# A change to a kernel

A Trainium2 kernel in raw Bass. Each change is traced through the code before it is run; then its result is given, and at the end why.

## The inputs

From the reference program:

~~~python
D_MODEL = 1024
BATCH = 1
SEQ = 256
DEPTH = 2
N_A = DEPTH // 2
N_B = DEPTH - N_A
N_DENSE = (DEPTH + 1) // 2
N_MOE = DEPTH // 2
N_MEM = 256
M_HEADS = 4
M_HEAD_DIM = 64
M_W = M_HEADS * M_HEAD_DIM
A_HEADS = 4
A_QK_DIM = 96
A_V_DIM = 192
A_CHUNK = 64
A_QK_W = A_HEADS * A_QK_DIM
A_V_W = A_HEADS * A_V_DIM
A_IN = 2 * A_QK_W + 2 * A_V_W + 2 * A_HEADS + M_W
MIX_A = A_V_W + M_W
B_HEADS = 6
Q_LORA = 384
KV_LORA = 256
QK_NOPE = 128
QK_ROPE = 64
V_HEAD = 128
B_QK_HEAD = QK_NOPE + QK_ROPE
B_IN = Q_LORA + M_W
MIX_B = B_HEADS * V_HEAD + M_W
ROPE_THETA = 10000.0
Q_BLOCK = 128
D_FF = 3584
N_EXPERTS = 8
TOP_K = 2
EPS = 1e-6
kernel_name = "yoco_mlstm_mla_memory_moe_block"
~~~

The reference program's inputs, by name, type and shape:

~~~text
x: float32 [1, 256, 1024]
mem: float32 [1, 256, 1024]
positions: int32 [1, 256]
a_norm: float32 [1, 1024]
a_w_in: float32 [1, 1024, 2568]
a_gate_bias: float32 [1, 8]
a_head_norm: float32 [1, 768]
a_w_out: float32 [1, 1024, 1024]
b_norm: float32 [1, 1024]
b_w_in: float32 [1, 1024, 640]
b_q_a_norm: float32 [1, 384]
b_w_uq: float32 [1, 384, 1152]
b_q_head_norm: float32 [1, 192]
b_w_out: float32 [1, 1024, 1024]
kv_norm: float32 [1024]
w_dkv: float32 [1024, 320]
kv_a_norm: float32 [256]
w_ukv: float32 [256, 1536]
k_head_norm: float32 [192]
mem_norm: float32 [2, 1024]
mem_w_kv: float32 [2, 1024, 512]
mem_q_norm: float32 [2, 64]
mem_k_norm: float32 [2, 64]
ffn_norm: float32 [2, 1024]
dense_w_gate_up: float32 [1, 1024, 7168]
dense_w_down: float32 [1, 3584, 1024]
moe_router: float32 [1, 1024, 8]
moe_w_gate_up: float32 [1, 8, 1024, 7168]
moe_w_down: float32 [1, 8, 3584, 1024]
~~~

## The kernel

This version passes the check below. Parts that the changes do not touch are left out, as marked.

~~~python
from contextlib import ExitStack
import numpy as np
import concourse.bass as bass
from concourse import mybir
ALU = mybir.AluOpType
ACT = mybir.ActivationFunctionType
AX = mybir.AxisListType
F32 = mybir.dt.float32
FR = mybir.dt.float32r
I32 = mybir.dt.int32
U32 = mybir.dt.uint32
P = 128
# ... lines 13 to 19 left out
def build(nc, T, out):
    SEQ, D = T["x"].shape[1:]
    NT = SEQ // P
# ... lines 23 to 37 left out
    FF = T["dense_w_down"].shape[1]
# ... lines 39 to 52 left out
    HD = D // 2
# ... lines 54 to 60 left out
    FB = 2 * P
    NB = FF // FB
    PER = 3 * NB
    W = 2 * FB
    FFN = [("gu", 0, 0), ("gu", 0, 1)]
    for b in range(1, NB):
        FFN += [("gu", b, 0), ("gu", b, 1), ("dn", b - 1, 0)]
    FFN.append(("dn", NB - 1, 0))
    assert NB % 2 == 0 and PER % SLOTS == 0 and PER % CUTS == 0 and len(FFN) == PER
# ... lines 70 to 77 left out
    def expert_parts(gu, dn, b, q):
        if q < 4:
            return [(cols(gu, g * FF + b * EB, g * FF + (b + 1) * EB)[:, 2 * q:2 * q + 2, :], slice(0, 2),
                     slice(g * EB, (g + 1) * EB)) for g in range(2)]
        f = 4 * b + 2 * (q - 4)
        return [(rows(dn)[:, f + kk:f + kk + 1, :], slice(kk, kk + 1), slice(0, D)) for kk in range(2)]
    def gu_item(b):
        return max(3 * b - 1, 0)
    def dn_item(b):
        return min(3 * b + 4, PER - 1)
    def ffn_parts(gu, dn, n):
        kind, b, h = FFN[n]
        if kind == "gu":
            return [(cols(gu, g * FF + b * FB, g * FF + (b + 1) * FB)[:, h * KH:(h + 1) * KH, :],
                     KH, slice(0, KH), slice(g * FB, (g + 1) * FB)) for g in range(2)]
        return [(rows(dn)[:, 2 * b + kk:2 * b + kk + 1, :], 2, slice(kk, kk + 1), slice(0, D)) for kk in range(2)]
    FFN0 = len(stream)
# ... lines 95 to 115 left out
    with ExitStack() as ctx:
# ... lines 117 to 119 left out
        def S(name):
            if name not in sems:
                sems[name] = ctx.enter_context(nc.semaphore(name))
            return sems[name]
        PS = ctx.enter_context(nc.psum_tensor("PS", [P, 8, 512], F32))
# ... lines 125 to 129 left out
        hhi = sb("hhi", [P, 2, SEQ], FR)
# ... lines 131 to 148 left out
        before = sb("before", [P, P])
# ... lines 150 to 182 left out
        def carve(at, *shape):
            n = int(np.prod(shape))
            v = arena[:, at:at + n]
            if len(shape) == 1:
                return v
            names = "abcd"[:len(shape)]
            return v.rearrange(f"p ({' '.join(names)}) -> p {' '.join(names)}",
                               **{c: s for c, s in zip(names, shape)})
        xflat = xn[:, :, :].rearrange("p a b -> p (a b)")
        tflat = xT[:, :, :].rearrange("p a b -> p (a b)")
        memS = tflat.rearrange("p (t d) -> p t d", t=NT)
        mqS = tflat[:, 0:512].rearrange("p (t n) -> p t n", t=NT)
        mqT = tflat[:, 512:1024].rearrange("p (a s) -> p a s", a=2)
        A0 = 4096
        grow = arena[0:NG, A0:A0 + P]
        qN = carve(A0, NT, aqw)
        kN = carve(A0 + NT * aqw, NT, aqw)
        og = carve(A0, NT, avw)
        qT = carve(5632, AH, SEQ)
        kT = carve(6656, AH, SEQ)
        VW = AV + 1
        v1 = carve(7680, NT, AH, VW)
        kS = carve(9224, NT, MW)
        gS = carve(9736, NT, 2 * AH)
        gat = xflat[0:AH, 0:8 * SEQ].rearrange("p (a b) -> p a b", a=8)
        gi, gf, gt, glf, gG, ga, gM, gone = (gat[:, r] for r in range(8))
        gm, gem = gf, gt
        gneg_hi, gneg_lo = gatr[0:AH, 3], gatr[0:AH, 7]
        gN = sb("gN", [P, 2, NT, AH])
        den = sb("den", [P, NT * AH])
        Dm = mix[:, :, :].rearrange("p a b -> p (a b)")[:, 0:AH * 384].rearrange("p (a b) -> p a b", a=AH)
        PmT = xflat[:, 0:AH * 384].rearrange("p (a b) -> p a b", a=AH)
        mP = xn[:, :, :].rearrange("p a (h m) -> p a h m", h=MH)
# ... lines 216 to 221 stand in the diff
        qF = carve(0, NT * BH, QKH)
        kTn = carve(2304, BH, SEQ)
        kTr = arena[0:ROPE, 3840:3840 + BH * SEQ].rearrange("p (h s) -> p h s", h=BH)
        kF = carve(5376, NT * BH, NOPE)
        kR = carve(6912, NT * BH, ROPE)
        zS = carve(7680, NT, KVL + ROPE)
        cqS = carve(8320, NT, QL)
        qR = xflat[:, 2 * D - NT * BH * ROPE:2 * D].rearrange("p (c n) -> p c n", n=ROPE)
        mqS1 = carve(9088, NT, MW)
        mqT1 = carve(9600, 2, SEQ)
        qTn = xT[:, 0:BH, :]
        qTr = xflat[0:ROPE, 0:BH * SEQ].rearrange("p (h s) -> p h s", h=BH)
        tmp = xflat[:, 0:NT * BH * ROPE].rearrange("p (c n) -> p c n", n=ROPE)
        krot = rot[:, 0:2].rearrange("p a t n -> p (a t n)").rearrange("p (t n) -> p t n", t=NT)
        sqF, ksq, qsq = xflat, arena[:, 2304:2304 + NT * BH * NOPE], carve(7680, NT, BH, QKH)
        vF = mix[:, :, 0:BH * VH].rearrange("p t (h b) -> p t h b", b=VH)
        Pb = carve(5376, BH, 384)
        PT = carve(0, BH, 384)
        o = 2 * NT * FB
        Sx = carve(o, NT, CAP); o += NT * CAP
        tok_f = carve(o, NT); o += NT
        gate, gate_next = carve(o, 1)[0:CAP], carve(o + 1, 1)[0:CAP]; o += 2
        xe_ = slice(0, CAP)
        NC = PASSES * NE
        iota = carve(o, CAP); o += CAP
        iotai = arena[:, o:o + CAP].bitcast(I32); o += CAP
        m8 = carve(o, NT, 8); o += NT * 8
        idxf = carve(o, NT, 8); o += NT * 8
        idx8 = arena[:, o:o + NT * 8].bitcast(U32).rearrange("p (a b) -> p a b", a=NT); o += NT * 8
        oh1 = carve(o, NT, NE); o += NT * NE
        oh2 = carve(o, NT, NE); o += NT * NE
        picked = carve(o, NT + 1, NE); o += (NT + 1) * NE
        first_slot = carve(o, CAP); o += CAP
# ... lines 255 to 306 left out
            t = tile[:, 0:groups(name)]
            if len(v.shape) == 4:
                t = t.rearrange("p (a b) -> p a b", a=v.shape[1])
            return t
        def sq_of(name):
            v = nview[name][0]
            n = int(np.prod(v.shape[1:]))
            if name in ("mq0", "mk0"):
                base = tflat[:, 1024:1024 + n]
            elif name == "mq1":
                base = xflat[:, 0:n]
            else:
                at = {"hm": 5632, "mk1": 5632 + NT * avw}[name]
                base = arena[:, at:at + n]
            if len(v.shape) == 4:
                return base.rearrange("p (a b c) -> p a b c", a=v.shape[1], b=v.shape[2])
            return base.rearrange("p (a b) -> p a b", a=v.shape[1])
        def bcast(ap, n):
            return bass.AP(ap.tensor, ap.offset, [list(d) for d in ap.ap] + [[0, n]])
        gcol = {}
        at = 0
        for name, n in (("a_norm", KD), ("b_norm", KD), ("kv_norm", KD), ("mem0", KD), ("mem1", KD), ("ffn0", KD),
                        ("ffn1", KD), ("head", avw // P), ("q_a", QL // P), ("kv_a", KVL // P),
                        ("memq0", 1), ("memq1", 1), ("memk0", 1), ("memk1", 1), ("kh", 1), ("qh", 1)):
            gcol[name] = at
            at += n
        assert at == NG
        block = ctx.enter_context(nc.Block())
        PLACED = [(half, t) for half in range(2) for t in range(NT)]
        KQT = [("k", rope, g) for rope in (False, True) for g in range(BH // 2)] + [("q", rope, g) for g in range(BH // 2) for rope in (False, True)]
        KQB = (4, 5, 6, 7, 4, 5, 2, 3, 6, 7, 4, 5)
        PTB = [6, 7, 3, 6, 7]
        X1B = (2, 3, 4, 5)
        def gu_bank(b):
# ... lines 341 to 346 stand in the diff
        def count(r, per_block, const):
            return const if r is None else r * (2 * per_block) + const
        def upto(i, per_expert, const):
            return i * per_expert + const
        def cut_item(b):
            return {0: [3], 1: [5]}.get(b, [n for n in (3 * b + 1, 3 * b + 2) if n < PER])
        def next_item(b):
            return 4 if b == 0 else 3 * b + 3
        W0 = stream[0][1].shape[2]
        FIRST = [slice(part * 2 * W0, (part + 1) * 2 * W0) for part in range(2)]
        def front_cut(n):
            w = int(np.prod(stream[n][1].shape[1:]))
            h, j = place[n], n % CUTS
            src, hi, lo = ring[:, h * SLOT:h * SLOT + w], whi[:, j, 0:w], wlo[:, j, 0:w]
            name = stream[n][0]
            of = {"memkv0": "mem0", "memkv1": "mem1", "dkv": "kv_norm", "cq": "b_norm", "mq": "b_norm"}
            part, half = name.split(".") if "." in name else (name, 0)
            if part not in of:
                return [(src, hi, lo, None)]
            nk = stream[n][1].shape[1]
            k0, g = w // nk, gcol[of[part]] + int(half) * KH
            return [(src[:, k * k0:(k + 1) * k0], hi[:, k * k0:(k + 1) * k0], lo[:, k * k0:(k + 1) * k0], gains[:, g + k:g + k + 1])
                    for k in range(nk)]
        def over(ap, n):
            dims = [list(d) for d in ap.ap]
            return bass.AP(ap.tensor, ap.offset, dims[:1] + [[0, n]] + dims[1:])
        MIXB = {"a": (2, 3, 0, 3), "b": (3, 0, 1, 1)}
        MIXN = {"a": (0, 1, 2, 3), "b": (1, 2, 3, 0)}
        def expert_bank(i, b):
            return 6 if is_first(i) and b == 1 else 0
        def expert_slot(i, b, q):
            m = expert_item(i, b, q)
            return m, (E0 + m) % SLOTS, (ECUT + m) % CUTS
# ... lines 380 to 383 left out
        def through(name):
            return item[name] + 1
        @block.sync
        def _(sp):
# ... lines 388 to 414 left out
            for n, (name, view) in enumerate(stream):
# ... lines 416 to 418 left out
                if view is None:
                    fill_ffn(place[n], T["dense_w_gate_up"][0], T["dense_w_down"][0], n - FFN0)
# ... lines 421 to 467 left out
            for n, (half, t) in enumerate(PLACED):
                sp.wait_ge(S("x_sum"), 10 + n)
                cols_ = slice(half * HD, (half + 1) * HD)
                sp.dma_start(out[0][t * P:(t + 1) * P, cols_], xres[:, t, cols_]).then_inc(S("rows_out"), 16)
# ... lines 472 to 581 left out
        def _(act):
# ... lines 583 to 596 left out
                        act.wait_ge(S(f"mem_in{g}"), 16)
                    if name == "x0":
                        act.wait_ge(S(f"x_in{g}"), 16)
                    if name in SUMMED:
                        act.wait_ge(S("x_sum"), SUMMED[name][g])
                    last = nc.scalar.activation(junk[:, g * w:(g + 1) * w], v[:, g], ACT.Square, scale=float(w) ** -0.5, accum_out=sums(name)[:, g:g + 1])
                last.then_inc(S("sums"), 1)
            def y_out():
                nc.scalar.activation(ys, PS[0:CAP, 4:6, :].rearrange("p a n -> p (a n)"), ACT.Copy, scale=gate[:, 0:1]).then_inc(S("y_out"), 1)
            def x_high(i):
                if is_first(i):
                    for half, (there, done) in enumerate((("half_gathered", "half_xhi"), ("gathered", "xhi_ready"))):
                        act.wait_ge(S(there), 1)
                        nc.scalar.activation(xhi[:, half * KH:(half + 1) * KH, xe_], PS[:, 6 + half, 0:KH * CAP].rearrange("p (k n) -> p k n", n=CAP),
                                             ACT.Copy).then_inc(S(done), 1)
                    return
                act.wait_ge(S("gathered"), i + 1)
                nc.scalar.activation(xhi[:, :, xe_], PS[:, 6:8, 0:4 * CAP].rearrange("p a (k n) -> p a k n", n=CAP),
                                     ACT.Copy).then_inc(S("xhi_ready"), 1)
            def hi_of(n, r=None):
                act.wait_ge(S("through"), count(r, 3, FFN0 + n - CUTS + 1))
                h = place[FFN0 + n]
                act.wait_ge(S(f"slot_full{h}"), count(r, 16, filled_at[FFN0 + n]))
                nc.scalar.activation(whi[:, (FFN0 + n) % CUTS, :], ring[:, h * SLOT:(h + 1) * SLOT], ACT.Copy).then_inc(S("highs"), 1)
            def block(b, r=None):
                for n in cut_item(b):
                    hi_of(n, r)
                act.wait_ge(S("through"), count(r, 3, FFN0 + gu_item(b) + 2))
                for t in range(NT):
                    last = nc.scalar.activation(sil[:, t], PS[:, gu_bank(b) + t, 0:FB], ACT.Silu, scale=rx[:, t:t + 1])
                last.then_inc(S("silu"), 1)
                if next_item(b) < PER:
                    hi_of(next_item(b), r)
# ... lines 630 to 636 stand in the diff
                with act.Fori(0, len(REST)) as r:
                    for b in (2, 3):
                        block(b, r)
                for b in (NB - 2, NB - 1):
                    block(b)
            def expert_hi(i, b, q):
                m, h, j = expert_slot(i, b, q)
                act.wait_ge(S("through"), upto(i, PERE, NS + m - CUTS + 1))
                act.wait_ge(S(f"slot_full{h}"), upto(i, EXPERT_FILLS, BASE_FILLS[h] + 32 * (m // SLOTS + 1)))
                nc.scalar.activation(whi[:, j, :], ring[:, h * SLOT:(h + 1) * SLOT], ACT.Copy).then_inc(S("highs"), 1)
            def hidden_high(n):
                act.wait_ge(S("h_turned"), n)
                nc.scalar.activation(hhiE, PS[:, 3, 0:4 * CAP].rearrange("p (c s) -> p c s", c=4), ACT.Copy).then_inc(S("h_high"), 1)
            def expert(i, last=False):
                first = is_first(i)
                for b in range(NBE):
                    if b == 0 and not first:
                        expert_hi(i, 0, 0)
                        expert_hi(i, 0, 1)
                    if b > 0 or not first:
                        expert_hi(i, b, 2)
                        hidden_high(i * NBE + (NB + b))
                    if b == 1 and not first:
                        y_out()
                    expert_hi(i, b, 3)
                    if b > 0 or not first:
                        expert_hi(i, b, 4)
                        expert_hi(i, b, 5)
                    else:
                        expert_hi(i, 1, 0)
                    act.wait_ge(S("through"), upto(i, PERE, NS + expert_item(i, b, 3) + 1))
                    nc.scalar.activation(silE, PS[0:CAP, expert_bank(i, b), :], ACT.Silu).then_inc(S("silu"), 1)
                    if b < NBE - 1:
# ... lines 670 to 684 left out
            def mem_turned(l, tb):
                for b in range(2):
                    act.wait_ge(S("mem_pt"), 4 * l + 2 * b + 1)
                    nc.scalar.activation(mPT[:, b, 0:2].rearrange("p h m q -> p (h m q)"), PS[:, tb + 2 * b, :],
                                         ACT.Copy).then_inc(S("mem_pt_even"), 1)
            def front_hi(n):
                if n >= CUTS:
                    act.wait_ge(S("through"), n - CUTS + 1)
                act.wait_ge(S(f"slot_full{place[n]}"), filled_at[n])
                for src, hi, _, gain in front_cut(n):
                    last = nc.scalar.activation(hi, src, ACT.Copy, scale=1.0 if gain is None else gain)
                last.then_inc(S("highs"), 1)
            def split_high(turned, done, gain_name, turn, bank, pair):
                act.wait_ge(S(turned), turn + 1)
                for k in (2 * pair, 2 * pair + 1):
                    s = k_gain(gain_name, k)
                    last = nc.scalar.activation(xhi[:, k, :], PS[:, bank, (k % 2) * SEQ:(k % 2 + 1) * SEQ], ACT.Copy,
                                                scale=1.0 if s is None else s)
                last.then_inc(S(done), 1)
            def memory_keys(l):
                act.wait_ge(S("through"), through(f"memkv{l}.1"))
                act.wait_ge(S("scaled"), nidx["mem"] + 1)
                for t in range(NT):
                    nc.scalar.activation(kS[:, t], PS[:, t, 0:MW], ACT.Copy, scale=rm[:, t:t + 1]).then_inc(S("kS"), 1)
# ... lines 709 to 712 left out
            def out_gate(half):
                act.wait_ge(S("through"), through(f"o{half}.1"))
# ... lines 715 to 719 left out
            nc.scalar.activation(table[:, :], ones[0:1, 0:1], ACT.Copy)
# ... lines 721 to 723 left out
            nc.scalar.activation(whi[:, 0, FIRST[0]], ring[:, FIRST[0]], ACT.Copy).then_inc(S("first_high"), 1)
            act.wait_ge(S(f"slot_full{place[0]}"), filled_at[0])
            nc.scalar.activation(whi[:, 0, FIRST[1]], ring[:, FIRST[1]], ACT.Copy).then_inc(S("highs"), 1)
# ... lines 727 to 733 left out
            for b in range(4):
                act.wait_ge(S("mem_t"), b + 1)
                nc.scalar.activation(memhi[:, 2 * b:2 * b + 2, :].rearrange("p a s -> p (a s)"), PS[:, b, :], ACT.Copy).then_inc(S("mem_high"), 1)
            front_hi(3)
            act.wait_ge(S("through"), through("gmq.1"))
            act.wait_ge(S("scaled"), nidx["x0"] + 1)
            for t in range(NT):
                last = nc.scalar.activation(gS[:, t], PS[:, 4 + t, 0:2 * AH], ACT.Copy, scale=rx[:, t:t + 1])
# ... lines 742 to 744 left out
            for t in range(NT):
                last = nc.scalar.activation(mqS[:, t], PS[:, 4 + t, 2 * AH:2 * AH + MW], ACT.Copy, scale=rx[:, t:t + 1])
# ... lines 747 to 754 left out
            act.wait_ge(S("through"), through("q.1"))
            for t in range(NT):
                last = nc.scalar.activation(qN[:, t], PS[:, 6 + t, 0:aqw], ACT.Copy, scale=rx[:, t:t + 1])
# ... lines 758 to 765 left out
            for b in range(2):
                last = nc.scalar.activation(qT[0:AQ, 2 * b:2 * b + 2, :], PS[0:AQ, 6 + b, :].rearrange("p (h s) -> p h s", h=2), ACT.Copy)
# ... lines 768 to 814 left out
            def spread(dst, banks, w, r, sem):
                for t in range(NT):
                    last = nc.scalar.activation(dst[:, t], PS[:, banks[t], 0:w], ACT.Copy, scale=r[:, t:t + 1])
                last.then_inc(S(sem), 1)
            def latent_high(turned, done, dst, banks, gain):
                act.wait_ge(S(turned), 1)
                for k in range(dst.shape[1]):
                    last = nc.scalar.activation(dst[:, k, :], PS[:, banks[k // 2], (k % 2) * SEQ:(k % 2 + 1) * SEQ], ACT.Copy,
# ... lines 823 to 826 left out
            def keys_values(g, banks):
                act.wait_ge(S("through"), through(f"ukv{g}"))
                for t in range(NT):
                    src = PS[:, banks[t], :].rearrange("p (h a n) -> p h a n", h=2, a=2)
                    nc.scalar.activation(kF4[:, t, 2 * g:2 * g + 2], src[:, :, 0], ACT.Copy, scale=rkv[:, t:t + 1])
                    last = nc.scalar.activation(vF[:, t, 2 * g:2 * g + 2], src[:, :, 1], ACT.Copy, scale=rkv[:, t:t + 1])
                last.then_inc(S("kv_out"), 1)
            def queries(g, banks):
                act.wait_ge(S("through"), through(f"uq{g}"))
                for t in range(NT):
                    last = nc.scalar.activation(qF4[:, t, 2 * g:2 * g + 2], PS[:, banks[t], 0:QW].rearrange("p (h n) -> p h n", h=2), ACT.Copy,
# ... lines 838 to 842 left out
            for pair in range(4):
                act.wait_ge(S("x2_t"), pair + 1)
                nc.scalar.activation(xhi[:, 2 * pair:2 * pair + 2, :].rearrange("p a s -> p (a s)"), PS[:, pair, :], ACT.Copy).then_inc(S("x2_high"), 1)
# ... lines 846 to 849 left out
            act.wait_ge(S("through"), through("dkv.1"))
# ... lines 851 to 859 left out
            act.wait_ge(S("through"), through("cq.1"))
# ... lines 861 to 865 left out
            act.wait_ge(S("through"), through("mq.0"))
# ... lines 867 to 891 left out
            def turned_out(u):
# ... lines 893 to 895 left out
                nc.scalar.activation(dst[:, 2 * g:2 * g + 2, :], PS[0:n, KQB[u], :].rearrange("p (h s) -> p h s", h=2), ACT.Copy,
# ... lines 897 to 912 left out
            def weights_out(u, n):
                act.wait_ge(S("att_pt"), u + 1)
                nc.scalar.activation(PT.rearrange("p a b -> p (a b)")[:, 512 * u:512 * u + n], PS[:, PTB[u], 0:n],
                                     ACT.Copy).then_inc(S("att_pt_act"), 1)
# ... lines 917 to 929 left out
            def x3_out(t, turned):
                act.wait_ge(S("x3_t"), turned)
                nc.scalar.activation(xT[:, 0:KH, t * P:(t + 1) * P], PS[:, 2 * t, :].rearrange("p (k n) -> p k n", n=P),
                                     ACT.Copy).then_inc(S("x3_even"), 1)
# ... lines 934 to 950 left out
            for q in (4, 5):
                m = q - 6
                h = (E0 + m) % SLOTS
                act.wait_ge(S("through"), more * (NE * PERE) + (NE * PERE + NS + m - CUTS + 1))
                act.wait_ge(S(f"slot_full{h}"), more * (NE * EXPERT_FILLS) + (NE * EXPERT_FILLS + BASE_FILLS[h]) + 32 * (m // SLOTS + 1))
                nc.scalar.activation(whi[:, (ECUT + m) % CUTS, :], ring[:, h * SLOT:(h + 1) * SLOT], ACT.Copy).then_inc(S("highs"), 1)
                if q == 4:
                    act.wait_ge(S("h_turned"), more * (NE * NBE) + (NE * NBE + NB))
                    nc.scalar.activation(xhi[:, 0:4, xe_], PS[:, 3, 0:4 * CAP].rearrange("p (c s) -> p c s", c=4), ACT.Copy).then_inc(S("h_high"), 1)
            for half in range(2):
                act.wait_ge(S("y_last"), half + 1)
                nc.scalar.activation(ys[:, half * HD:(half + 1) * HD], PS[0:CAP, 4 + half, :], ACT.Copy, scale=gate[:, 0:1]).then_inc(S("y_half"), 1)
        @block.tensor
        def _(pe):
# ... lines 965 to 994 left out
            def project(name, banks, xh, xl, turned=None):
                nk, w = stream[item[f"{name}.0"]][1].shape[1:]
                for half in range(KD // nk):
                    n = item[f"{name}.{half}"]
                    j = n % CUTS
                    parts = [(half * KH + kk, t, slice(t * P, (t + 1) * P), slice(kk * w, (kk + 1) * w)) for kk in range(nk) for t in range(NT)]
# ... lines 1001 to 1022 left out
                    last.then_inc(S("through"), 1)
# ... lines 1024 to 1045 left out
            def project_mixed(name, turned, order, r, t, half=None):
                n, i = item[f"{name}{r}"], order.index(r)
                j, x_ = n % CUTS, slice(t * P, (t + 1) * P)
                for group in (range(2),) if half is None else ((0,), (1,)):
                    parts = [(PS[:, 4 + 2 * t + hh, :], 2 * r + kk, slice(kk * D + hh * HD, kk * D + (hh + 1) * HD), kk)
                             for kk in range(2) for hh in group]
                    pe.wait_ge(S(f"{turned}_high"), i + 1)
                    pe.wait_ge(S("highs"), n + 1)
                    for out_, k, c, kk in parts:
                        mm(out_, lhsT=xhi[:, k, x_], rhs=whi[:, j, c], start=(i == 0 and kk == 0), stop=False)
                    pe.wait_ge(S("lows"), n + 1)
                    for out_, k, c, kk in parts:
                        mm(out_, lhsT=xhi[:, k, x_], rhs=wlo[:, j, c], start=False, stop=False)
                    pe.wait_ge(S(f"{turned}_low"), i + 1)
                    for out_, k, c, kk in parts:
                        last = mm(out_, lhsT=xlo[:, k, x_], rhs=whi[:, j, c], start=False, stop=(i == 3 and kk == 1))
# ... lines 1062 to 1064 left out
            def latent_part(name, banks, xh, xl, ready):
# ... lines 1066 to 1068 left out
                parts = [(t, k, slice(t * P, (t + 1) * P), slice(k * w, (k + 1) * w)) for t in range(NT) for k in range(nk)]
# ... lines 1070 to 1077 left out
                last.then_inc(S("through"), 1)
# ... lines 1079 to 1169 left out
            pe.wait_ge(S("og"), 1)
            project("o1", (2, 3), xhi, xlo)
            pe.wait_ge(S("h_out"), 1)
            mem_attention(0, memkT[:, 0], mqT, 4)
            project("memkv1", (0, 1), memhi, memlo)
            mem_turn(0, 4)
            pe.wait_ge(S("og"), 2)
            pe.wait_ge(S("hm_gated"), 1)
            turn_mixed("a", "mix_t", 0)
            turn_mixed("a", "mix_t", 1)
            pe.wait_ge(S("kS"), 2 * NT)
            pe.wait_ge(S("memv"), 2)
            mem_attention_out(0, 1)
            turn_mixed("a", "mix_t", 2)
            for r in range(2):
                for t in range(NT):
                    last = project_mixed("aout", "mix", MIXN["a"], r, t)
                last.then_inc(S("through"), 1)
            pe.wait_ge(S("scaled"), nidx["mk1"] + 1)
            turn_memory(kS, 2).then_inc(S("memk_t"), 1)
            pe.wait_ge(S("mixed"), 1)
            turn_mixed("a", "mix_t", 3)
            project_mixed("aout", "mix", MIXN["a"], 2, 0)
            project_mixed("aout", "mix", MIXN["a"], 3, 0).then_inc(S("projected"), 1)
            project_mixed("aout", "mix", MIXN["a"], 2, 1).then_inc(S("through"), 1)
            pe.wait_ge(S("memkT"), 2)
            pe.wait_ge(S("x_sum"), 1)
            for pair in range(4):
                turn_pair(xres, 2 * pair, 0, X1B[pair])
            project_mixed("aout", "mix", MIXN["a"], 3, 1, "projected").then_inc(S("through"), 1)
            for pair in range(4):
                pe.wait_ge(S("x_sum"), 2 + pair // 2)
                turn_pair(xres, 2 * pair, 1, X1B[pair]).then_inc(S("x1_t"), 1)
            def three(out_, xh, xl, wh, wl, first, last):
                mm(out_, lhsT=xh, rhs=wh, start=first, stop=False)
                mm(out_, lhsT=xh, rhs=wl, start=False, stop=False)
                return mm(out_, lhsT=xl, rhs=wh, start=False, stop=last)
            def gate_up(b, r=None, between=None):
                for h in range(2):
                    if h == 1 and between:
                        between()
                    n = gu_item(b) + h
                    j = (FFN0 + n) % CUTS
                    if b == 0:
                        parts = [(k, h * KH + k, t, slice(t * P, (t + 1) * P)) for k in range(KH) for t in range(NT)]
                        pe.wait_ge(S("highs"), FFN0 + n + 1)
                        for k, kx, t, x_ in parts:
                            if k % 2 == 0 and t == 0:
                                pe.wait_ge(S("x1_high"), kx // 2 + 1)
                            mm(PS[:, t, :], lhsT=xhi[:, kx, x_], rhs=whi[:, j, k * W:(k + 1) * W], start=(kx == 0), stop=False)
                        pe.wait_ge(S("lows"), FFN0 + n + 1)
                        for k, kx, t, x_ in parts:
                            mm(PS[:, t, :], lhsT=xhi[:, kx, x_], rhs=wlo[:, j, k * W:(k + 1) * W], start=False, stop=False)
                        for k, kx, t, x_ in parts:
                            if k % 2 == 0 and t == 0:
                                pe.wait_ge(S("x1_low"), kx // 2 + 1)
                            last = mm(PS[:, t, :], lhsT=xlo[:, kx, x_], rhs=whi[:, j, k * W:(k + 1) * W], start=False, stop=(kx == KD - 1))
                        last.then_inc(S("through"), 1)
                        continue
                    pe.wait_ge(S("lows"), count(r, 3, FFN0 + n + 1))
                    for k in range(KH):
                        for t in range(NT):
                            x_ = slice(t * P, (t + 1) * P)
                            last = three(PS[:, gu_bank(b) + t, :], xhi[:, h * KH + k, x_], xlo[:, h * KH + k, x_], whi[:, j, k * W:(k + 1) * W],
                                         wlo[:, j, k * W:(k + 1) * W], h == 0 and k == 0, h == 1 and k == KH - 1)
                    last.then_inc(S("through"), 1)
            def down(b, r=None, tiles=range(NT)):
                n = dn_item(b)
                pe.wait_ge(S("lows"), count(r, 3, FFN0 + n + 1))
                j = (FFN0 + n) % CUTS
                pe.wait_ge(S("h_low"), count(r, 1, b + 1))
                if b == NB - 1:
                    for t, hh in ((0, 0), (0, 1), (1, 0), (1, 1)):
                        for kk in range(2):
                            c0, x_ = kk * D + hh * HD, slice(t * P, (t + 1) * P)
                            last = three(PS[:, 4 + 2 * t + hh, :], xhi[:, kk, x_], xlo[:, kk, x_], whi[:, j, c0:c0 + HD],
                                         wlo[:, j, c0:c0 + HD], False, kk == 1)
                        if t + hh == 1:
                            last.then_inc(S("projected"), 1)
                    last.then_inc(S("through"), 1)
                    return
                for kk in range(2):
                    for t in tiles:
                        for hh in range(2):
                            c0, x_ = kk * D + hh * HD, slice(t * P, (t + 1) * P)
                            last = three(PS[:, 4 + 2 * t + hh, :], hhi[:, kk, x_], hlo[:, kk, x_], whi[:, j, c0:c0 + HD],
                                         wlo[:, j, c0:c0 + HD], b == 0 and kk == 0, b == NB - 1 and kk == 1)
                if NT - 1 in tiles:
                    last.then_inc(S("through"), 1)
            def turn_hidden(b, r=None):
                pe.wait_ge(S("h_ready"), count(r, 1, b + 1))
                for kk in range(2):
                    for t in range(NT):
                        last = tr(PS[:, turn_bank(b), kk * SEQ + t * P:kk * SEQ + (t + 1) * P], hn[:, t, kk * P:(kk + 1) * P])
# ... lines 1264 to 1280 stand in the diff
            down(NB - 2, tiles=(1,))
            down(NB - 1)
            pe.wait_ge(S("x_sum"), 4)
            for pair in range(4):
                turn_pair(xres, 2 * pair, 0, pair)
            for pair in range(4):
                pe.wait_ge(S("x_sum"), 5 + pair // 2)
                turn_pair(xres, 2 * pair, 1, pair).then_inc(S("x2_t"), 1)
            project("dkv", (4, 5), xhi, xlo, "x2")
            project("cq", (6, 7), xhi, xlo)
            pe.wait_ge(S("zS"), 1)
            turn_latent(zS, 2, (2,), "ckv_t")
            project("mq", (0, 1), xhi, xlo)
            pe.wait_ge(S("cqS"), 1)
            turn_latent(cqS, 3, (4, 5), "cq_t")
            latent_part("ukv0", (6, 7), hhi, hlo, "ckv_low")
            pe.wait_ge(S("mqS"), 2)
            latent_part("ukv1", (0, 1), hhi, hlo, "ckv_low")
            latent_part("ukv2", (2, 3), hhi, hlo, "ckv_low")
            pe.wait_ge(S("scaled"), nidx["mq1"] + 1)
            pe.wait_ge(S("cq_low"), 1)
            turn_memory(mqS1, 4).then_inc(S("mq_t"), 1)
            pe.wait_ge(S("kv_out"), 1)
            latent_part("uq0", (6, 7), xhi, xlo, "cq_low")
            pe.wait_ge(S("kv_out"), 3)
            mem_attention(1, memkT[:, 1], mqT1, 0)
            latent_part("uq1", (4, 5), xhi, xlo, "cq_low")
            pe.wait_ge(S("q_out"), 1)
            latent_part("uq2", (6, 7), xhi, xlo, "cq_low")
            def turn_kq(u):
                who, rope, g = KQT[u]
                for h in (2 * g, 2 * g + 1):
                    for t in range(NT):
                        c = t * BH + h
# ... lines 1315 to 1394 left out
            project_mixed("bout", "mixb", BORDER, 3, 1).then_inc(S("through"), 1)
# ... lines 1396 to 1400 left out
            last.then_inc(S("through"), 1)
            project_mixed("bout", "mixb", BORDER, 1, 0)
            project_mixed("bout", "mixb", BORDER, 2, 0).then_inc(S("projected"), 1)
            project_mixed("bout", "mixb", BORDER, 1, 1).then_inc(S("through"), 1)
# ... lines 1405 to 1418 left out
            project_mixed("bout", "mixb", BORDER, 2, 1, "projected").then_inc(S("through"), 1)
# ... lines 1420 to 1452 left out
            def expert_cut(i, b, q, j, parts):
# ... lines 1454 to 1457 left out
                if b == 0 and q == 0:
# ... lines 1459 to 1468 left out
                    last.then_inc(S("through"), 1)
# ... lines 1470 to 1477 left out
                last.then_inc(S("through"), 1)
            def expert_gate_up(i, b, between=None):
                for q in range(4):
                    if q == 1 and between:
                        between()
                    _, _, j = expert_slot(i, b, q)
                    expert_cut(i, b, q, j, [
                        (PS[0:CAP, expert_bank(i, b) + g, :], xhi[:, 2 * q + kk, xe_], xlo[:, 2 * q + kk, xe_], kk * D + g * EB, q == 0 and kk == 0,
                         q == 3 and kk == 1) for kk in range(2) for g in range(2)])
            def expert_down(i, b, f, between=None):
                for q in (4, 5):
                    if q == 5 and between:
                        between()
                    _, _, j = expert_slot(i, b, q)
                    expert_cut(i, b, q, j, [
                        (PS[0:CAP, 4 + hh, :], hhiE[:, 2 * (q - 4) + kk, :], hloE[:, 2 * (q - 4) + kk, :], kk * D + hh * HD,
                         f == 0 and q == 4 and kk == 0, f == NBE - 1 and q == 5 and kk == 1) for kk in range(2) for hh in range(2)])
            def turn_expert(n):
                pe.wait_ge(S("h_ready"), n)
                for c in range(4):
                    last = tr(PS[:, 3, c * CAP:(c + 1) * CAP], hnE[:, c * P:(c + 1) * P])
                last.then_inc(S("h_turned"), 1)
# ... lines 1500 to 1503 left out
            def expert(i, last=False):
                first = is_first(i)
                for b in range(NBE):
                    expert_gate_up(i, b, (lambda: turn_expert(NB + 1)) if first and b == 1 else None)
# ... lines 1508 to 1510 left out
                    if b > 0:
                        if not first and b == 1:
                            pe.wait_ge(S("y_out"), i)
                        pe.wait_ge(S("h_low"), i * NBE + (NB + b))
                        if last and b == NBE - 1:
                            expert_down(i, b, b - 1, between=lambda: turn_expert(i * NBE + (NB + NBE)))
                            continue
                        expert_down(i, b, b - 1)
                    elif not first:
                        pe.wait_ge(S("h_low"), i * NBE + NB)
                        expert_down(i, 0, NBE - 1)
                    if b > 0 or not first:
                        turn_expert(i * NBE + (NB + b + 1))
# ... lines 1524 to 1527 left out
            pe.wait_ge(S("h_low"), more * (NE * NBE) + (NE * NBE + NB))
            for q, halves in ((4, (0, 1)), (5, (0,)), (5, (1,))):
                pe.wait_ge(S("lows"), more * (NE * PERE) + (NE * PERE + ECUT + q - 5))
                j = (ECUT + q - 6) % CUTS
                for hh in halves:
                    for kk in range(2):
                        c, c0 = 2 * (q - 4) + kk, kk * D + hh * HD
# ... lines 1535 to 1540 left out
                pe.wait_ge(S("y_half"), half + 1)
                mm(PS[:, (6, 7, 0, 1)[n], :], lhsT=Sx[0:CAP, t, :], rhs=ys[:, half * HD:(half + 1) * HD], start=True, stop=True).then_inc(S("y_last"), 1)
        @block.vector
        def _(dve):
            v = nc.vector
            chain = [0]
            def then(ins):
                chain[0] += 1
                ins.then_inc(S("dve_step"), 1)
                dve.wait_ge(S("dve_step"), chain[0])
            def norm(name, meanwhile=None):
                e, (src, dst, w), g = nidx[name], nview[name], groups(name)
                dst = src if dst is None else dst
                if name not in OWN_SUMS:
                    dve.wait_ge(S("squares"), squares_no[name])
                    v.tensor_reduce(shaped(sums(name), name), sq_of(name), AX.X, ALU.add).then_inc(S("sums"), 1)
                if meanwhile:
                    meanwhile()
                dve.wait_ge(S("rstds"), e + 1)
                if name in KEPT:
                    v.tensor_copy(KEPT[name][:, :], rstd[:, e % 2, 0:g]).then_inc(S("scaled"), 1)
                    return
                last = v.tensor_tensor(dst, src, bcast(shaped(rstd[:, e % 2, :], name), w), ALU.mult)
                last.then_inc(S("scaled"), 1)
            def lo_of(n, r=None):
                dve.wait_ge(S("highs"), count(r, 3, FFN0 + n + 1))
                h, j = place[FFN0 + n], (FFN0 + n) % CUTS
                v.tensor_tensor(wlo[:, j, :], ring[:, h * SLOT:(h + 1) * SLOT], whi[:, j, :].bitcast(F32),
                                ALU.subtract).then_inc(S("lows"), 1)
            def block(b, r=None):
                for n in cut_item(b):
                    lo_of(n, r)
                dve.wait_ge(S("silu"), count(r, 1, b + 1))
                for t in range(NT):
# ... lines 1575 to 1586 stand in the diff
                    block(b)
                with dve.Fori(0, len(REST)) as r:
                    for b in (2, 3):
                        block(b, r)
                for b in (NB - 2, NB - 1):
                    block(b)
            def expert_lo(i, b, q):
                m, h, j = expert_slot(i, b, q)
                dve.wait_ge(S("highs"), upto(i, PERE, ECUT + m + 1))
                v.tensor_tensor(wlo[:, j, :], ring[:, h * SLOT:(h + 1) * SLOT], whi[:, j, :].bitcast(F32),
                                ALU.subtract).then_inc(S("lows"), 1)
            def hidden_low(n):
                dve.wait_ge(S("h_high"), n)
                v.tensor_tensor(hloE, PS[:, 3, 0:4 * CAP].rearrange("p (c s) -> p c s", c=4), hhiE.bitcast(F32),
                                ALU.subtract).then_inc(S("h_low"), 1)
            def gates():
                dve.wait_ge(S("gate2_exp"), 1)
                then(v.tensor_scalar(gt2[:, 4:6], gt2[:, 2:4], 1.0, None, ALU.add))
                then(v.reciprocal(gt2[:, 6:8], gt2[:, 4:6]))
                then(v.tensor_tensor(gt2[:, 8:10], gt2[:, 6:8], gt2[:, 2:4], ALU.mult))
                ends = [list(d) for d in ranks.ap]
                both = bass.AP(oh1.tensor, oh1.offset, ends[:1] + [[NT * NE, 2], [NE, NT], [1, NE]])
                then(v.tensor_tensor(hits, both, bass.AP(ranks.tensor, ranks.offset, ends[:1] + [[0, 2], [NE, NT], [1, NE]]), ALU.mult))
                then(v.tensor_reduce(place_at[:, 0].rearrange("p (c t) -> p c t", c=2), hits, AX.X, ALU.add))
                then(v.tensor_scalar(place_at[:, 1], place_at[:, 0], float(CAP), float((NE - 1) * CAP), ALU.is_ge, ALU.mult))
                then(v.tensor_tensor(place_at[:, 2], place_at[:, 0], place_at[:, 1], ALU.add))
                then(v.scalar_tensor_tensor(out=place_at[:, 1].rearrange("p (c t) -> p c t", c=2), in0=bass.AP(idxf.tensor, idxf.offset, ends[:1] + [[1, 2], [NE, NT]]),
                                            scalar=float(CAP), in1=place_at[:, 2].rearrange("p (c t) -> p c t", c=2), op0=ALU.mult, op1=ALU.add))
                then(v.tensor_copy(place_i, place_at[:, 1]))
                v.tensor_copy(pay[:, :, :, 0], gt2[:, 6:10].rearrange("p (c t) -> p c t", c=2))
                for w in (1, 2):
                    last = v.tensor_copy(pay[:, :, :, w], over(tok_f, 2))
                last.then_inc(S("gates"), 1)
            def next_dispatch(i, last):
# ... lines 1621 to 1637 left out
            def gathered(i):
                if is_first(i):
                    for half, (there, done) in enumerate((("half_xhi", "half_xlo"), ("xhi_ready", "xlo_ready"))):
                        dve.wait_ge(S(there), 1)
                        ks = slice(half * KH, (half + 1) * KH)
# ... lines 1643 to 1648 left out
            def expert(i, last=False):
                first = is_first(i)
                for b in range(NBE):
# ... lines 1652 to 1654 left out
                    if b > 0 or not first:
                        expert_lo(i, b, 2)
                        hidden_low(i * NBE + (NB + b))
# ... lines 1658 to 1663 left out
                    dve.wait_ge(S("silu"), i * NBE + (NB + b + 1))
                    v.tensor_tensor(hnE, PS[0:CAP, expert_bank(i, b) + 1, :], silE, ALU.mult).then_inc(S("h_ready"), 1)
# ... lines 1666 to 1723 left out
            def values_out(half, banks):
                dve.wait_ge(S("through"), through(f"v{half}.1"))
# ... lines 1726 to 1791 left out
            dve.wait_ge(S("through"), through("k.1"))
# ... lines 1793 to 1858 left out
            dve.wait_ge(S("through"), through("aout3"))
# ... lines 1860 to 1894 left out
            dve.wait_ge(S("through"), FFN0 + PER)
# ... lines 1896 to 2060 left out
            dve.wait_ge(S("through"), through("bout2"))
# ... lines 2062 to 2106 left out
            for q in (4, 5):
# ... lines 2108 to 2112 left out
                if q == 4:
                    dve.wait_ge(S("h_high"), more * (NE * NBE) + (NE * NBE + NB))
# ... lines 2115 to 2139 left out
~~~

## The check

Each version is built for the chip and then run in the instruction-level simulator with its race detector on. The run must end, and the outputs must be finite and agree with the reference within bounds. A version can fail by a data race, a semaphore race, a deadlock, NaN or inf, wrong values, a read of memory that it has not written, or a refusal by the build. The simulator fills memory that was never written with NaN and refuses most reads of bytes that still belong to an earlier tile.

## Change 1, to the kernel above

~~~diff
--- before.py
+++ after.py
@@ -216,6 +216,7 @@
         mPT = xT[:, :, :].rearrange("p a b -> p (a b)").rearrange("p (t h m q) -> p t h m q", t=NT, h=MH, m=2)
         sil = carve(0, NT, FB)
         hn = carve(NT * FB, NT, FB)
+        hT = carve(4096, 2, SEQ)
         silE, hnE = carve(0, EB)[0:CAP], carve(NT * FB, EB)[0:CAP]
         hhiE, hloE = (h[:, :, :].rearrange("p a s -> p (a s)")[:, 0:4 * CAP].rearrange("p (c s) -> p c s", s=CAP)
                       for h in (hhi, hlo))
@@ -341,6 +342,8 @@
             return 2 if b == 1 else 0
         def turn_bank(b):
             return 0 if b == 0 else 3
+        def turned_hidden(b):
+            return PS[:, turn_bank(b), :].rearrange("p (a s) -> p a s", a=2) if b == NB - 1 else hT
         def hidden(b):
             return (xhi[:, 0:2, :], xlo[:, 0:2, :]) if b == NB - 1 else (hhi[:, :, :], hlo[:, :, :])
         REST = range(2, NB - 2, 2)
@@ -630,7 +633,7 @@
                 else:
                     front_hi(item["dkv.0"])
                 act.wait_ge(S("h_turned"), count(r, 1, b + 1))
-                nc.scalar.activation(hidden(b)[0], PS[:, turn_bank(b), :].rearrange("p (a s) -> p a s", a=2), ACT.Copy).then_inc(S("h_high"), 1)
+                nc.scalar.activation(hidden(b)[0], turned_hidden(b), ACT.Copy).then_inc(S("h_high"), 1)
             def dense():
                 for b in (0, 1):
                     block(b)
@@ -1264,17 +1267,14 @@
                 last.then_inc(S("h_turned"), 1)
             gate_up(0)
             pe.wait_ge(S("x1_low"), 4)
-            gate_up(1, between=lambda: turn_hidden(0))
+            gate_up(1)
             down(0)
-            turn_hidden(1)
             with pe.Fori(0, len(REST)) as r:
                 for b in (2, 3):
                     gate_up(b, r)
                     down(b - 1, r)
-                    turn_hidden(b, r)
             gate_up(NB - 2)
             down(NB - 3)
-            turn_hidden(NB - 2)
             gate_up(NB - 1)
             down(NB - 2, tiles=(0,))
             turn_hidden(NB - 1)
@@ -1575,12 +1575,20 @@
                     last = v.scalar_tensor_tensor(out=hn[:, t], in0=PS[:, gu_bank(b) + t, FB:2 * FB], scalar=rx[:, t:t + 1], in1=sil[:, t],
                                                   op0=ALU.mult, op1=ALU.mult)
                 last.then_inc(S("h_ready"), 1)
+                if b < NB - 1:
+                    dve.wait_ge(S("h_ready"), count(r, 1, b + 1))
+                    for i in range(4):
+                        for j in range(4):
+                            rows_, cols_ = slice(32 * i, 32 * i + 32), slice(32 * j, 32 * j + 32)
+                            last = v.transpose(hT[cols_].rearrange("p kk (t q s) -> p t kk q s", t=NT, q=4)[:, :, :, i, :],
+                                               hn[rows_].rearrange("p t (kk q f) -> p t kk q f", kk=2, q=4)[:, :, :, j, :])
+                    last.then_inc(S("h_turned"), 1)
                 if next_item(b) < PER:
                     lo_of(next_item(b), r)
                 else:
                     front_lo(item["dkv.0"])
                 dve.wait_ge(S("h_high"), count(r, 1, b + 1))
-                v.tensor_tensor(hidden(b)[1], PS[:, turn_bank(b), :].rearrange("p (a s) -> p a s", a=2), hidden(b)[0].bitcast(F32),
+                v.tensor_tensor(hidden(b)[1], turned_hidden(b), hidden(b)[0].bitcast(F32),
                                 ALU.subtract).then_inc(S("h_low"), 1)
             def dense():
                 for b in (0, 1):
~~~

### Trace

1. Hunks in order.
 - `hT = carve(4096, 2, SEQ)`: new F32 view of arena columns 4096..4607.
 - `turned_hidden(b)`: PSUM bank `turn_bank(b)` for b = NB-1, otherwise `hT`.
 - ACT high part: now reads `turned_hidden(b)`, after the same `h_turned` wait.
 - PE: `turn_hidden` is dropped for every b except NB-1, and with it each `pe.wait_ge(S("h_ready"), ...)`, the PE transposes into bank 0 or 3, and the `h_turned` increments.
 - DVE: a self-wait on `h_ready`, 16 `v.transpose` calls from `hn` to `hT`, one `h_turned` increment. The low part reads `turned_hidden(b)`.

2. Constants. FF = 3584 and FB = 256, so NB = 14 and PER = 42. `REST = range(2, 12, 2)` gives 5 trips. `count(r, 1, b + 1)` is 2r + b + 1: trip 0 gives 3 and 4, trip 2 gives 7 and 8, trip 4 gives 11 and 12. b = 12 gives 13 and b = 13 gives 14.

3. Space. `sil` holds columns 0..511 and `hn` 512..1023. `hT` at 4096..4607 lies over `og` (4096..5631), `grow` and later `kTr` (3840..5375). `og` belongs to the attention phase, and `kTr` is written after the dense phase. The last `hT` readers are the b = 12 high and low parts. DVE performs the low part before `h_low`, and `down(12)` waits for that `h_low`. The exact `og` reads are left out. No printed line puts an access to `og` or `kTr` inside the dense blocks.

4. Does the transpose compute the right thing? The output is `hT[32j+f, kk, 128t+32i+s]` and the input is `hn[32i+s, t, 128kk+32j+f]`. Both views have shape [32, 2, 2, 32] with blocks in (t, kk) order, so each 32x32 block lands as the former PE transpose placed it. VectorE transposes in 32x32 blocks within SBUF, per the Trainium skill's VectorE page. Each operand starts on a multiple of 32 partitions, and there is a single tensor input. Whether the builder accepts a 4-byte, multi-block transpose is something the Trainium skill does not say. The element mapping holds.

5. DVE read-after-write on `hn`: does the transpose see finished data? The same page warns that the pipeline drain does not make this safe on one engine. The increment `last.then_inc(S("h_ready"), 1)` sits on the second `scalar_tensor_tensor`, and `dve.wait_ge(S("h_ready"), count(r, 1, b + 1))` follows it. For b = 0 the value is 1, for b = 2, r = 0 it is 3, and for b = 12 it is 13. The wait closes this.

6. `hT` handed on and reused. ACT waits for `h_turned` at b+1, raised by the last of the 16 in-order transposes. DVE waits for `h_high` at b+1 before its own read of `hT`, so that read is also behind the transposes. The next block's transposes follow the wait on the next `h_ready`, whose producer is later in the DVE queue than the subtract. ACT's read is finished once `h_high` has been waited on. No overlap here.

7. Two engines now raise `h_turned`. DVE brings it to 13 for b = 0..12. PE raises it to 14 in `turn_hidden(NB - 1)` after `h_ready` reaches 14, and DVE produces that value after its thirteenth `h_turned`. A wait for 14 can be met in only one way.

8. Removed waits. `turn_hidden` held `pe.wait_ge(S("h_ready"), ...)`. Besides guarding `hn`, that wait told PE that DVE had read the up half of the gate/up banks. DVE also waits on `silu` before it, so `h_ready` covered ACT's read of the gate half too. The banks come from `return 2 if b == 1 else 0`: b = 0 uses banks 0,1; b = 1 uses 2,3; b = 2, 3, 4, ... all use 0,1.

9. First blocks. `gate_up(0)` writes 0,1 and `gate_up(1)` writes 2,3, which are disjoint. `down(0)` waits for `h_low` 1, which DVE raises after its `h_ready` 1. So `gate_up(2)` finds banks 0,1 fully read. The early part is ordered.

10. Trip 0, PE order: `gate_up(2)`, `down(1)`, `gate_up(3)`. What orders `gate_up(3)` writing banks 0,1 after block 2's reads of them? `down(1)` waits for `h_low` 2, raised by block 1, before block 2's reads. It also waits for `lows` of `dn_item(1)` = 7. `gate_up(3)` with h = 0 waits for `lows` of `gu_item(3)` = 8.

11. Where is item 8 cut? `cut_item(2)` is [7, 8]. On DVE, `for n in cut_item(b): lo_of(n, r)` stands before `dve.wait_ge(S("silu"), ...)`, so `lows` for item 8 is raised before DVE reads bank 0 or 1 for block 2. On ACT, `hi_of(8)` likewise stands before the Silu calls. Item 9 is `next_item(2)`, cut on DVE after `h_ready`, but it gates only h = 1. The h = 0 half has already issued `mm` with start on `PS[:, 0, :]` and `PS[:, 1, :]`.

12. Could anything else close it? PE's `lows` and `h_low` waits are the only ones between `gate_up(2)` and `gate_up(3)`. The value of CUTS is not printed, but it changes only when `hi_of(8)` may start, never placing it after the Silu. `down(1)` uses banks 4..7 and merely takes time, which is not an order. ACT's Silu read of columns 0..255 and DVE's read of 256..511 of banks 0 and 1 are therefore unordered against `gate_up(3)`'s overwrite.

13. Middle and last. In trip 2, b = 3 has the same gap. Across the back edge, `gate_up(2, r+1)` follows `down(2, r)`, which waits only for the `h_low` of the block before the one still being read. `gate_up(13)` follows `down(11)` and meets block 12's reads in the same way. `turn_hidden(13)` keeps its wait, and it and `down(12, tiles=(0,))` avoid banks 0,1.

14. Weighing. The addressing, `hT` reuse and `h_turned` counts close. The missing order on PSUM banks 0,1 between block 2's ACT and DVE reads and `gate_up(3)` is structural, present on every trip. The forecast is a data race report there; a build refusal of the transpose form is the lesser risk, and wrong values would follow only if timing made the overwrite real without a report.

Verdict before the run: it fails with a data race (chance of passing: 6 in 100).

### Result

The version failed with a data race.

~~~text
RaceCondition: Single-core race (core 0)
WRITE(hhi) without proper synchronization with prior op READ(hhi) which is PE instruction #825, but this WRITE is only synchronized with PE instructions through #820.
Prior Instruction I-4270 :  PE Matmult out=[dt.float32@PS_set+2560:[[4096, 128], [1, 512]]] in=[dt.float32r@wlo_set+4608:[[6144, 128], [1, 512]], dt.float32r@hhi_set:[[512, 128], [1, 128]]] start_tensor_calc=False stop_tensor_calc=False tile_size=(128, 128) tile_position=(0, 0) 
Current Instruction I-2185 : ACT Activation wait:S[h_turned]>=2 out=[dt.float32r@hhi_set:[[512, 128], [1, 512]]] in=[dt.float32@arena_set+4096:[[10112, 128], [1, 512]], 0, 1, 0] func=ActivationFunctionType.Copy  update:S[h_high]++1
~~~

## Trying a fix

The waiting write is ACT's `hidden(1)[0]` copy: it waits for `h_turned` 2, reads `hT` and fills `hhi`. The earlier read is PE #825, a `down(0)` matmul: `hhi` as stationary operand, output at PS+2560, bank 5. Before the change PE ran `turn_hidden(1)` after `down(0)`, so `h_turned` 2 covered those reads. Now DVE raises it straight after `h_ready` 2, without regard to `down(0)`; the deleted `turn_hidden` calls set this off. Every b from 1 to NB-2 has the gap. ACT must wait for `dn_item(b - 1)` in `through`; placed there, `h_high` carries the order to DVE's `hlo` write. The same deletions opened steps 8 to 13's gap on banks 0 and 1, so `gate_up` gets an `h_ready` wait.

~~~diff
--- before.py
+++ after.py
@@ -633,4 +633,6 @@
                 else:
                     front_hi(item["dkv.0"])
+                if 0 < b < NB - 1:
+                    act.wait_ge(S("through"), count(r, 3, FFN0 + dn_item(b - 1) + 1))
                 act.wait_ge(S("h_turned"), count(r, 1, b + 1))
                 nc.scalar.activation(hidden(b)[0], turned_hidden(b), ACT.Copy).then_inc(S("h_high"), 1)
@@ -1209,4 +1211,6 @@
                 return mm(out_, lhsT=xl, rhs=wh, start=False, stop=last)
             def gate_up(b, r=None, between=None):
+                if b > 1:
+                    pe.wait_ge(S("h_ready"), count(r, 1, b))
                 for h in range(2):
                     if h == 1 and between:
~~~

For b = 1 ACT now waits for `through` FFN0+5, the end of `down(0)`; each trip adds 6. `down(b - 1)` needs only `lows` and `h_low` raised earlier, so no cycle appears. `gate_up(b)` waits for `h_ready` b, the count the deleted `turn_hidden(b - 1)` used. Remaining risks: the multi-block transpose may place values otherwise than step 4 expects, or left-out lines may use columns 4096..4607 or lean on the old PE order. Passing is likely. Chance of passing: 82 in 100.

The patched version passed the check.

The pass confirms both waits together; neither was tried alone, and nothing was run on a chip. The `through` wait cures the reported fault. The `h_ready` wait closes the bank gap, with more order than `gate_up(2)` needs in trip 0, where `down(0)` already covers banks 0 and 1. ACT's copy into `hhi` can no longer overlap `down(b - 1)`; the VectorE transposes stay. Waiting on DVE before `h_turned` was another place.

## Why change 1 failed

The rule comes from the code: a write into a single buffer needs an order after its last reader. PE's own increment, placed after `down`, gave that order before the change. A chip is exposed too: the Trainium skill's architecture page calls unsynchronised concurrent access to the same memory a real hazard. Whether timing would corrupt data was not run.

The trace in hindsight. Right kind, wrong pair. Steps 8 to 13 decided it with PSUM banks 0 and 1, and step 14 is false in "a data race report there": the report names `hhi`. Step 9's "The early part is ordered" holds for the banks that it traces, 0 to 3, but not for `hhi`. Step 8 listed the lost `h_ready` wait, but not that PE's `h_turned` increment had come after `down`.

The bank gap itself checks out: `gate_up(3)` starts on `lows` for item 8, which DVE raises without waiting for block 2's Silu, and `down(1)` needs only `h_low` 2 besides its own `lows`. No run reports it, and the patched version does not have it. The failing run had already settled step 4's build doubt, since it built and ran. The pass adds that the values agree, and for the checker it settles step 3's overlap doubt, which rested partly on left-out lines.

To carry over. When a step moves to another engine and takes its semaphore increment along, list everything the old engine had finished before that increment, including reads of buffers that the waiter overwrites next, as well as the waits removed with the step.
